# A change to a kernel

A Trainium2 kernel in raw Bass. Each change is traced through the code before it is run; then its result is given, and at the end why.

## The inputs

From the reference program:

~~~python
D_MODEL = 1024
BATCH = 1
SEQ = 512
DEPTH = 2
DEC_BATCH = 1
DEC_SEQ = 256
PAST_LEN = 128
RMS_EPS = 1e-6
HEAD_DIM = 64
NEG_INF = -1e30
A_PATTERNS = ((128, 1), (512, 4), (2048, 16))
A_GROUPS = 3
A_HEADS_PER_GROUP = 4
A_HEADS = A_GROUPS * A_HEADS_PER_GROUP
A_BLOCK = 64
A_IN = 3 * A_HEADS * HEAD_DIM
A_OUT = A_HEADS_PER_GROUP * HEAD_DIM
T5_BUCKETS = 32
T5_MAX_DISTANCE = 1024
B_HEADS = 12
B_Q_RANK = 384
B_KV_RANK = 256
B_NOPE = 64
B_ROPE = 32
B_V = 64
B_IN = B_Q_RANK + B_KV_RANK + B_ROPE
B_OUT = B_HEADS * B_V
B_QBLOCK = 128
ROPE_THETA = 10000.0
EVEN_IN = A_IN + B_IN
EVEN_OUT = A_OUT + B_OUT
GRID_W = 64
C_HEADS = 16
C_WIN_ROWS = 8
C_WIN_COLS = 16
C_COL_BLOCK = 16
C_KEY_COLS = C_COL_BLOCK + C_WIN_COLS
C_IN = 3 * C_HEADS * HEAD_DIM
C_OUT = C_HEADS * HEAD_DIM
N_EXPERTS = 16
EXPERT_FF = 1024
CAPACITY_FACTOR = 2
N_EVEN = (DEPTH + 1) // 2
N_ODD = DEPTH // 2
kernel_name = "hybrid_dilated_mla_natten_ec_moe_encoder"
_drawn_inputs = setup_inputs
def setup_inputs(seed: int = 0) -> dict:
    key = jax.random.key(seed)
    ks = jax.random.split(key, 24)
    def nrm(k, shape, scale):
        return jax.random.normal(k, shape, jnp.float32) * scale
    def gain(k, shape):
        return 1.0 + 0.02 * jax.random.normal(k, shape, jnp.float32)
    return {
        "x_prompt": jax.random.normal(ks[0], (BATCH, SEQ, D_MODEL), jnp.float32),
        "x_sample": jax.random.normal(ks[1], (DEC_BATCH, DEC_SEQ, D_MODEL), jnp.float32),
        "ln_mix_g": gain(ks[2], (DEPTH, D_MODEL)),
        "w_in_even": nrm(ks[3], (N_EVEN, D_MODEL, EVEN_IN), D_MODEL ** -0.5),
        "g_qa": gain(ks[4], (N_EVEN, B_Q_RANK)),
        "w_qb": nrm(ks[5], (N_EVEN, B_Q_RANK, B_HEADS * (B_NOPE + B_ROPE)), B_Q_RANK ** -0.5),
        "g_kva": gain(ks[6], (N_EVEN, B_KV_RANK)),
        "w_kvb": nrm(ks[7], (N_EVEN, B_KV_RANK, B_HEADS * (B_NOPE + B_V)), B_KV_RANK ** -0.5),
        "t5_table": nrm(ks[8], (T5_BUCKETS, A_HEADS), 0.2),
        "w_out_even": nrm(ks[9], (N_EVEN, EVEN_OUT, D_MODEL), EVEN_OUT ** -0.5),
        "w_in_odd": nrm(ks[10], (N_ODD, D_MODEL, C_IN), D_MODEL ** -0.5),
        "rpb": nrm(ks[11], (N_ODD, C_HEADS, 2 * C_WIN_ROWS - 1, 2 * C_WIN_COLS - 1), 0.2),
        "w_out_odd": nrm(ks[12], (N_ODD, C_OUT, D_MODEL), C_OUT ** -0.5),
        "ln_ffn_g": gain(ks[13], (DEPTH, D_MODEL)),
        "router": nrm(ks[14], (DEPTH, D_MODEL, N_EXPERTS), D_MODEL ** -0.5),
        "w_gate": nrm(ks[15], (DEPTH, N_EXPERTS, D_MODEL, EXPERT_FF), D_MODEL ** -0.5),
        "w_up": nrm(ks[16], (DEPTH, N_EXPERTS, D_MODEL, EXPERT_FF), D_MODEL ** -0.5),
        "w_down": nrm(ks[17], (DEPTH, N_EXPERTS, EXPERT_FF, D_MODEL), EXPERT_FF ** -0.5),
        "final_g": gain(ks[18], (D_MODEL,)),
    }
def setup_inputs(seed=0):
    import zlib
    import numpy as np
    out = dict(_drawn_inputs(seed))
    spreads = {}
    factors = {'ln_mix_g': 3.587,
     'g_qa': 7.273,
     'g_kva': 5.216,
     't5_table': 2.775,
     'final_g': 8.403,
     'ln_ffn_g': 5.22}
    for name, (base, spread) in spreads.items():
        noise = np.random.default_rng([zlib.crc32(name.encode()), seed]).standard_normal(out[name].shape)
        drawn = base * np.exp(spread * noise) if base else spread * noise
        out[name] = __import__('jax').numpy.asarray(drawn.astype(out[name].dtype))
    for name, factor in factors.items():
        out[name] = (out[name] * factor).astype(out[name].dtype)
    return out
~~~

## The kernel

This version passes the check below. Parts that the changes do not touch are left out, as marked.

~~~python
from contextlib import ExitStack
import concourse.bass as bass
from concourse import mybir
F32 = mybir.dt.float32
F32R = mybir.dt.float32r
U32 = mybir.dt.uint32
ALU = mybir.AluOpType
ACT = mybir.ActivationFunctionType
AX = mybir.AxisListType
P = 128
D = 1024
DC = D // P
PROMPT, SAMPLE = 512, 256
TOK = PROMPT + SAMPLE
NT = TOK // P
HALF = TOK // 2
HD = 64
EPS = 1e-6
# ... lines 19 to 22 left out
QR, KVR, ROPE = 384, 256, 32
# ... lines 24 to 26 left out
GRID = 64
CB = 16
NB = GRID // CB
C_ROWS, S_ROWS = PROMPT // GRID, SAMPLE // GRID
WIN = 3 * CB
DROWS = 15
NE = 16
FF = 1024
CAP_P, CAP_S = 2 * PROMPT // NE, 2 * SAMPLE // NE
CAP = CAP_P + CAP_S
OROW = AH * (HD + 2)
SLAB = 256
SLOTS = 3
A_BLOCKS = 16
S_AT, S_END = 32, 32 + NE
HIGH = 3.0e38
ARENA = 33920
# ... lines 44 to 47 left out
PARTS = 6
def after(n):
    return n + 3
class Unit:
    def __init__(self, nq, heads, kt, tiles, first_key, tile, last):
        self.nq, self.heads, self.kt, self.tiles = nq, heads, kt, tiles
        self.nk = kt * len(tiles)
        self.first_key = first_key
        self.tile = tile
        self.last = last
# ... lines 58 to 84 left out
    part = ap[:, 0:PROMPT] if t < 4 else ap[:, PROMPT:TOK]
# ... lines 86 to 92 left out
    part = ap[:, 0:PROMPT] if t < NB else ap[:, PROMPT:TOK]
# ... lines 94 to 100 left out
def program(nc, x_in, gains, w_a, w_qb, w_kvb, w_out, w_c, t5, onehot, rpb, router, w_gate, w_up, w_down,
            final_g, ident_in, col_mask, q_table, rope_in, y_out):
    es = ExitStack()
    with es:
        def sb(name, shape, dt=F32):
            return es.enter_context(nc.sbuf_tensor(name, shape, dt))
        def ps(name, shape):
            return es.enter_context(nc.psum_tensor(name, shape, F32))
        def sem(name):
            return es.enter_context(nc.semaphore(name))
# ... lines 111 to 116 left out
        xn_dram = [dram(f"normed_rows{l}", (TOK, D)) for l in range(2)]
        acc_dram = [dram(f"residual_rows{l}", (TOK, D)) for l in range(2)]
        with ExitStack() as shared:
            def part(name, *shape):
# ... lines 121 to 127 left out
        with ExitStack() as shared:
            shared.enter_context(nc.sbuf_tensor("below_hT", [P, NT * D], F32))
            n_hi = part("n_hi", DC, TOK)
            shared.enter_context(nc.sbuf_tensor("below_n_lo", [P, DC * TOK + C_PARTS_AT], F32))
            n_lo = part("n_lo", DC, TOK)
            qk_hi, qk_lo, v_hi, v_lo = (part(f"c_{k}", DC, 2 * P) for k in ("qk_hi", "qk_lo", "v_hi", "v_lo"))
            assert C_PARTS_AT + DC * TOK + 4 * DC * 2 * P <= ARENA - DC * D
        with ExitStack() as shared:
            shared.enter_context(nc.sbuf_tensor("below_arena", [P, NT * D + 2 * DC * TOK], F32))
            wo_hi = part("wo_hi", DC, D)
            shared.enter_context(nc.sbuf_tensor("below_wo_lo", [P, C_PARTS_AT + DC * TOK - DC * D], F32))
            wo_lo = part("wo_lo", DC, D)
            assert C_PARTS_AT + DC * TOK + DC * D <= ARENA - DC * D
        with ExitStack() as shared:
# ... lines 142 to 144 left out
            a_hi = part("a_hi", SLOTS, DC, SLAB)
            assert SLOTS * SLAB == TOK
        x = sb("x", [P, NT, D])
        hT = sb("hT", [P, DC, TOK])
# ... lines 149 to 157 stand in the diff
        rden = sb("rden", [P, 16, AH])
        stat = sb("stat", [P, 5, NT])
        rstd = sb("rstd", [P, 5, NT])
        bstat = sb("bstat", [P, 2, NT])
        brstd = sb("brstd", [P, 2, NT])
        class Carve:
            def __init__(self, at=0):
                self.at = at
# ... lines 166 to 176 left out
        proj_ps = ps("proj_ps", [P, 2, 512])
        score_ps = ps("score_ps", [P, 2, 512])
        pT_ps = ps("pT_ps", [P, 2, 512])
        o_ps = ps("o_ps", [P, 2, 512])
        seeded = []
        def slots(name):
# ... lines 183 to 189 stand in the diff
            eng.wait_ge(ended, 5 * (phases.index(name) + 1))
        settled = sem("settled")
        def settle(eng):
            eng.sem_inc(settled, 1)
        consts_in = sem("consts_in")
        class Norm:
            def __init__(self, name, k):
# ... lines 197 to 221 stand in the diff
                for t in range(NT):
                    act.activation(self.xn[:, t], x[:, t], ACT.Copy, scale=rstd[:, self.k, t:t + 1]).then_inc(norm_scaled, 1)
            def dve_stats(self, dve):
                dve.wait_ge(norm_squares, self.t0 + NT)
# ... lines 226 to 232 stand in the diff
                    for half in range(2):
                        n = self.n0 + 2 * t + half
                        pe.wait_ge(norm_evac, after(n - 2))
                        for c in range(4):
# ... lines 237 to 248 stand in the diff
                dve.wait_ge(consts_in, CONSTS)
                for n in range(2 * NT):
                    t, half = n // 2, n % 2
# ... lines 252 to 266 stand in the diff
                base, rows, row0 = (0, C_ROWS, 2 * t) if t < 4 else (PROMPT, S_ROWS, 2 * (t - 4))
                return [[a[:, 4 * half:4 * half + 4, base:base + NB * rows * CB].rearrange("p k (b r c) -> p k b r c", b=NB, r=rows)[:, :, :, row0 + r]
                         for a in (n_hi, n_lo)] for r in range(P // GRID)]
            def rows(self, n):
                if self.name == "mix0":
                    return [self.scaled_rows[:, n % 2].rearrange("p (c t) -> p c t", c=4)]
                slot = self.scaled_rows[:, n % 2].rearrange("p (c r b w) -> p c r b w", c=4, r=P // GRID, b=NB)
                return [slot[:, :, r] for r in range(P // GRID)]
            def act_hi(self, act, beside):
                for n in range(2 * NT):
                    if n in beside:
                        beside[n](act)
                    act.wait_ge(norm_evac, after(self.n0 + n))
                    for (hi, lo), rows in zip(self.places(n // 2, n % 2), self.rows(n)):
                        last = act.activation(hi, rows, ACT.Copy)
                    last.then_inc(self.hi_made, 1)
# ... lines 283 to 287 left out
        norm_scaled = sem("norm_scaled")
        norm_turned = slots("norm_turned")
        norm_evac = slots("norm_evac")
        rows_stored = sem("rows_stored")
        class Attention:
            def __init__(self, name, carve, bias):
# ... lines 294 to 306 left out
            def pe(self, pe, units, u0, t0, q, k, v, o_sb, beside=None):
                n, tile = len(units), 0
                for j in range(n + 4):
                    if j < n:
                        u = units[j]
                        pe.wait_ge(self.negated if self.bias else self.exped, after(u0 + j - 2))
# ... lines 313 to 422 left out
            def __init__(self, name):
                self.ready = slots(f"{name}_ready")
                self.act_out = slots(f"{name}_act_out")
                self.dve_out = slots(f"{name}_dve_out")
# ... lines 427 to 429 left out
            def pe(self, pe, blocks, h0, first=0):
                for n in range(first, len(blocks)):
                    self.pe_one(pe, blocks, h0, n)
# ... lines 433 to 465 left out
        def copy_to(dst, src, scale=None):
# ... lines 467 to 480 left out
        def cols(a, b, rows=P):
# ... lines 482 to 548 left out
            def split_lo(self, dve, s):
                dve.wait_ge(self.slab_hi, after(s))
                dve.tensor_tensor(a_lo[:, s % SLOTS], self.raw(s), a_hi[:, s % SLOTS].bitcast(F32), ALU.subtract).then_inc(self.slab_lo, 1)
# ... lines 552 to 735 left out
                def step(ins):
                    steps[0] += 1
                    ins.then_inc(self.chain, 1)
                    dve.wait_ge(self.chain, steps[0])
# ... lines 740 to 751 left out
                def step(ins):
                    steps[0] += 1
                    ins.then_inc(self.chain, 1)
                    dve.wait_ge(self.chain, steps[0])
# ... lines 756 to 767 left out
                def step(ins):
                    steps[0] += 1
                    ins.then_inc(self.joining, 1)
                    pool.wait_ge(self.joining, steps[0])
# ... lines 772 to 864 left out
            def sp(self, sp):
                with sp.Fori(1, B_PAIRS) as i:
                    sp.wait_ge(self.proj.ready, after(8 * i - 1))
                    sp.dma_start(self.wq, w_qb[i]).then_inc(self.pair_in, 16)
                    sp.dma_start(self.wkv, w_kvb[i]).then_inc(self.pair_in, 16)
# ... lines 870 to 949 left out
                def beside(d):
                    if d == 0:
                        pe.wait_ge(self.pair_in, 32 * i + 64)
                    self.proj.pe_one(pe, self.blocks(), 4 * i + 4, d)
# ... lines 954 to 995 left out
        class MixerC:
# ... lines 997 to 1055 left out
            def sp_first(self, sp):
                sp.dma_start(self.w, w_c[0]).then_inc(self.w_in, 16)
                sp.dma_start(self.w1, w_c[1]).then_inc(self.w1_in, 16)
# ... lines 1059 to 1071 left out
            def sp(self, sp):
                with sp.Fori(0, C_PAIRS // 2 - 1) as c:
                    self.sp_couple(sp, c)
                self.sp_couple(sp, C_PAIRS // 2 - 1, last=True)
# ... lines 1076 to 1078 left out
            def split_lo(self, pool, n, hi, dst, src=None):
                pool.wait_ge(self.w_hi, after(n))
                pool.tensor_tensor(dst[:], self.w if src is None else src, hi[:].bitcast(F32), ALU.subtract).then_inc(self.w_lo, 1)
# ... lines 1082 to 1107 left out
            def pool(self, pool):
                pool.wait_ge(self.mask_in, 16)
                with pool.Fori(0, C_PAIRS // 2 - 1) as c:
                    self.pool_couple(pool, c)
                self.pool_couple(pool, C_PAIRS // 2 - 1, last=True)
# ... lines 1113 to 1117 left out
            def pe_pair(self, pe, c, par, last=False):
# ... lines 1119 to 1121 left out
                def beside(d):
                    if d == 0:
                        pe.wait_ge(self.w_lo, after(3 * c + 2 + 2 * par))
                    self.proj.pe_one(pe, blocks, h0, d)
# ... lines 1126 to 1160 left out
            def dve_early(self, dve):
                dve.memset(self.q, 0.0).then_inc(self.zeroed, 1)
            def dve(self, dve):
# ... lines 1164 to 1171 left out
                with dve.Fori(0, C_PAIRS // 2 - 1) as c:
                    attend(c, 0, self.proj.dve_beside(dve, copies, 6 * c + 4))
                    attend(c, 1, self.proj.dve_beside(dve, copies, 6 * c + 6))
                    self.proj.out(dve, 1, copies, 6 * c + 6, first=4)
# ... lines 1176 to 1229 stand in the diff
                self.work = c(PROMPT)
# ... lines 1231 to 1293 stand in the diff
        gateT = sb("gateT", [P, 2 * NE])
        class Experts:
            def __init__(self):
                n = "moe"
# ... lines 1298 to 1330 left out
            def hi(self, run, i):
                half, slot = divmod(self.part_slot(run, i), PARTS // 2)
                return w_hi[half][:, slot]
            def lo(self, run, i):
                return w_lo[self.raw_slot(run, i)][:]
            def load(self, sp, run, e, i, first=False):
                m, s = i // NS, i % NS
                src = (w_gate, w_up, w_down)[m].rearrange("l e k n -> (l e) k n")[e - (m == 2)]
                if not first:
                    sp.wait_ge(self.used, after(self.number(run, e, i) - RAW))
                slot = self.raw_slot(run, i)
                sp.dma_start(self.raw[:, slot], src[s * SL * P:(s + 1) * SL * P, :].rearrange("(c p) n -> p c n", p=P)
                             ).then_inc(self.w_in[slot], 16)
            def sp_first(self, l):
                def f(sp):
                    for i in range(2 * NS):
                        self.load(sp, "first", NE * l, i, first=(l == 0))
                    for i in range(NS):
                        self.load(sp, "step", NE * l + 1, i, first=(l == 0))
                return f
            def sp(self, l):
                def f(sp):
# ... lines 1353 to 1358 left out
                    for s in range(NS):
                        slot = self.raw_slot("step", s)
                        sp.wait_ge(self.used, after(self.number("step", e1, s) - RAW))
# ... lines 1362 to 1364 left out
            def act_split_early(self, l):
                def f(act):
                    act.wait_ge(rows_stored, 16 * 2 * NT * (l + 1))
                    for i in range(PARTS):
                        self.split_hi(act, "first", NE * l, i)
                return f
            def pool_split_early(self, l):
                return lambda pool: [self.split_lo(pool, "first", NE * l, i) for i in range(PARTS)]
# ... lines 1373 to 1379 left out
            def split_lo(self, dve, run, e, i):
                dve.wait_ge(self.w_hi, after(self.number(run, e, i)))
                dve.tensor_tensor(self.lo(run, i), self.raw[:, self.raw_slot(run, i)], self.hi(run, i).bitcast(F32),
                                  ALU.subtract).then_inc(self.w_lo, 1)
# ... lines 1384 to 1491 left out
            def dve_x_lo(self, dve, e):
                dve.wait_ge(self.x_hi, after(e))
                dve.tensor_tensor(x_lo[:], self.xeT, x_hi[:].bitcast(F32), ALU.subtract).then_inc(self.x_lo, 1)
            def dve_h_lo(self, dve, e):
                dve.wait_ge(self.h_hi, after(e))
                dve.tensor_tensor(h_lo[:].rearrange("p (b c) t -> p b (c t)", b=2), o_ps[:, :, 0:4 * CAP],
                                  h_hi[:].bitcast(F32).rearrange("p (b c) t -> p b (c t)", b=2), ALU.subtract).then_inc(self.h_lo, 1)
            def dve_hid(self, dve, run, e):
                dve.wait_ge(self.silued, after(e))
                dve.wait_ge(self.used, after(self.number(run, e, 2 * NS - 1)))
                dve.wait_ge(self.h_turned, after(e - 1))
                dve.tensor_tensor(self.hid[:CAP, :], self.silu[:CAP, :], score_ps[:CAP].rearrange("p b n -> p (b n)"),
                                  ALU.mult).then_inc(self.hidden, 1)
# ... lines 1505 to 1542 left out
            def scatter(self, pool, l, e):
# ... lines 1544 to 1547 left out
                pool.indirect_dma_start(acc_dram[l], bass.IndirectOffsetOnAxis(self.scatter_idx[:CAP, :], 0),
                                        self.y[:CAP, :], None, compute_op=ALU.add).then_inc(self.scattered, 16)
            def pool(self, l):
                def f(pool):
# ... lines 1552 to 1555 left out
                        self.gather(pool, l, e + 1)
                        self.scatter(pool, l, e - 1)
                    self.scatter(pool, l, e1 - 2)
                    self.scatter(pool, l, e1 - 1)
# ... lines 1560 to 1569 stand in the diff
        final_gain = fc(D)
        y_sb = fc(NT, D)
        final_in, final_y, final_stored = sem("final_gain_in"), sem("final_y"), sem("final_stored")
        def run(eng, steps):
            for n in phases:
                for f in steps.get(n, ()):
                    f(eng)
                if n != "final":
                    end_phase(eng, n)
        block = es.enter_context(nc.Block())
        @block.sync
        def _(sp):
# ... lines 1582 to 1587 left out
            def load_x(sp):
                load_tiles(sp, x_in)
                sp.dma_start(ident[:], ident_in).then_inc(consts_in, 16)
                sp.dma_start(gcol[:], gains).then_inc(consts_in, 16)
                sp.dma_start(router_sb[:], router).then_inc(consts_in, 16)
                mix_a.sp_early(sp)
                mix_c.windows(sp)
            def reload_x(l, name):
# ... lines 1596 to 1616 stand in the diff
                for t in range(NT):
# ... lines 1618 to 1642 stand in the diff
            def final_dve(dve):
                final.dve_stats(dve)
                dve.wait_ge(final_in, 16)
# ... lines 1646 to 1659 stand in the diff
        n = np.abs(rel)
        large = 8 + (np.log(np.maximum(n, 1) / 8) / np.log(1024 / 8) * 8).astype(np.int32)
        return np.where(rel > 0, 16, 0) + np.where(n < 8, n, np.minimum(large, 15))
    onehot = np.zeros((33, 1024), np.float32)
    for at, n, zero, kind in ((0, 512, 255, 0), (512, 256, 127, 1), (768, 256, 127, 2)):
# ... lines 1665 to 1676 left out
    for first, j, deltas in ((0, 0, (0, 1)), (2, 1, (-1, 0, 1)), (5, 3, (-1, 0))):
# ... lines 1678 to 1687 left out
    scale = np.float32(96 ** -0.5)
# ... lines 1689 to 1691 left out
def kernel(x_prompt, x_sample, ln_mix_g, w_in_even, g_qa, w_qb, g_kva, w_kvb, t5_table, w_out_even,
# ... lines 1693 to 1697 left out
    def rows(w):
        return a(w).reshape(-1, P, w.shape[-1]).transpose(1, 0, 2)
    def column(g):
        return a(g).reshape(-1, P).T
# ... lines 1702 to 1712 left out
    wc = np.concatenate([wc_v, wc_qk], axis=1).reshape(3 * C_PAIRS // 2, P, DC, 2 * P)
    rpb_wide = np.zeros((2 * C_PAIRS, DROWS, 64), a(rpb).dtype)
    rpb_wide[:, :, 16:47] = a(rpb)[0]
# ... lines 1716 to 1722 stand in the diff
        "w_out": np.stack([rows(a(w_out_even)[0]), rows(a(w_out_odd)[0])]),
        "w_c": wc,
        "t5": a(t5_table),
# ... lines 1726 to 1740 left out
~~~

## The check

Each version is built for the chip and then run in the instruction-level simulator with its race detector on. The run must end, and the outputs must be finite and agree with the reference within bounds. A version can fail by a data race, a semaphore race, a deadlock, NaN or inf, wrong values, a read of memory that it has not written, or a refusal by the build. The simulator fills memory that was never written with NaN and refuses most reads of bytes that still belong to an earlier tile.

## Change 1, to the kernel above

~~~diff
--- before.py
+++ after.py
@@ -149,9 +149,9 @@
         aT = sb("aT", [P, DC, TOK])
         arena = sb("arena", [P, ARENA])
         ident = sb("ident", [P, P])
-        gcol = sb("gcol", [P, 37])
+        gcol = sb("gcol", [P, 38])
         g_of = {"mix0": gcol[:, 0:8], "ffn0": gcol[:, 8:16], "mix1": gcol[:, 16:24], "ffn1": gcol[:, 24:32]}
-        gq, gkv = gcol[:, 32:35], gcol[:, 35:37]
+        gq, gkv, eps = gcol[:, 32:35], gcol[:, 35:37], gcol[:, 37:38]
         router_sb = sb("router_sb", [P, 2, DC, NE])
         nmax = sb("nmax", [P, 16, AH])
         den = sb("den", [P, 16, AH])
@@ -183,7 +183,7 @@
             s = sem(name)
             seeded.append(s)
             return s
-        phases = ["mix0", "a", "b", "out0", "ffn0", "route0", "moe0", "mix1", "c", "out1", "ffn1", "route1", "moe1", "final"]
+        phases = ["mix0", "a", "b", "mid0", "moe0", "mix1", "c", "mid1", "moe1", "final"]
         ended = sem("ended")
         def end_phase(eng, name):
             eng.drain().then_inc(ended, 1)
@@ -197,25 +197,22 @@
                 self.name, self.k = name, k
                 c = Carve(ARENA - 8 * D)
                 self.xn = c(NT, D)
-                self.junk = Carve(DC * D)(D) if name.startswith("ffn") else c(D)
+                self.junk = c(D)
                 self.split = name in ("mix0", "mix1")
                 if self.split:
                     self.scaled_rows = c(2, 512)
                     self.hi_made = sem(f"norm_hi_made_{name}")
-                self.reloads = ("mix0", "mix1", "final").index(name) + 1 if name in ("mix0", "mix1", "final") else 0
+                self.reloads = k + 1
                 self.t0, self.n0 = NT * k, 2 * NT * k
             def act_squares(self, act):
                 for t in range(NT):
-                    if self.reloads and t % 2 == 0:
+                    if t % 2 == 0:
                         act.wait_ge(x_loaded[t // 2], 16 * self.reloads)
-                    if not self.reloads:
-                        act.wait_ge(out_added, after(2 * NT * (self.k // 2) + NT + t))
                     if t:
                         act.wait_ge(norm_squares, self.t0 + t)
                     act.activation(self.junk, x[:, t], ACT.Square, accum_out=stat[:, self.k, t:t + 1]).then_inc(norm_squares, 1)
             def act(self, act):
-                if self.reloads:
-                    self.act_squares(act)
+                self.act_squares(act)
                 act.wait_ge(norm_mean, self.k + 1)
                 act.activation(rstd[:, self.k], rstd[:, self.k], ACT.Sqrt).then_inc(norm_root, 1)
                 act.wait_ge(norm_rstd, self.k + 1)
@@ -226,7 +223,7 @@
                 dve.tensor_scalar(rstd[:, self.k], stat[:, self.k], 1.0 / D, EPS, ALU.mult, ALU.add).then_inc(norm_mean, 1)
                 dve.wait_ge(norm_root, self.k + 1)
                 dve.reciprocal(rstd[:, self.k], rstd[:, self.k]).then_inc(norm_rstd, 1)
-            def pe(self, pe, beside=None):
+            def pe(self, pe):
                 pe.wait_ge(consts_in, CONSTS)
                 for t in range(NT):
                     pe.wait_ge(norm_scaled, self.t0 + t + 1)
@@ -237,12 +234,6 @@
                             k = 4 * half + c
                             last = pe.transpose(proj_ps[:, half, c * P:(c + 1) * P], self.xn[:, t, k * P:(k + 1) * P], ident[:])
                         last.then_inc(norm_turned, 1)
-                    if beside and t:
-                        pe.wait_ge(norm_evac, after(self.n0 + 2 * t - 1))
-                        beside(pe, t - 1)
-                if beside:
-                    pe.wait_ge(norm_evac, after(self.n0 + 2 * NT - 1))
-                    beside(pe, NT - 1)
             def dve(self, dve):
                 self.dve_stats(dve)
                 g = g_of[self.name]
@@ -252,15 +243,11 @@
                     dve.wait_ge(norm_turned, after(self.n0 + n))
                     gg = g[:, 4 * half:4 * half + 4]
                     src = proj_ps[:, half].rearrange("p (c t) -> p c t", c=4)
-                    if self.split:
-                        slot = self.scaled_rows[:, n % 2].rearrange("p (c t) -> p c t", c=4)
-                        dve.tensor_tensor(slot, src, gg.unsqueeze(2).to_broadcast([P, 4, P]), ALU.mult).then_inc(norm_evac, 1)
-                        dve.wait_ge(self.hi_made, n + 1)
-                        for (hi, lo), rows in zip(self.places(t, half), self.rows(n)):
-                            last = dve.tensor_tensor(lo, rows, hi.bitcast(F32), ALU.subtract)
-                        continue
-                    dve.tensor_tensor(hT[:, 4 * half:4 * half + 4, t * P:(t + 1) * P], src,
-                                      gg.unsqueeze(2).to_broadcast([P, 4, P]), ALU.mult).then_inc(norm_evac, 1)
+                    slot = self.scaled_rows[:, n % 2].rearrange("p (c t) -> p c t", c=4)
+                    dve.tensor_tensor(slot, src, gg.unsqueeze(2).to_broadcast([P, 4, P]), ALU.mult).then_inc(norm_evac, 1)
+                    dve.wait_ge(self.hi_made, n + 1)
+                    for (hi, lo), rows in zip(self.places(t, half), self.rows(n)):
+                        last = dve.tensor_tensor(lo, rows, hi.bitcast(F32), ALU.subtract)
             def places(self, t, half):
                 if self.name == "mix0":
                     return [[a[:, 4 * half:4 * half + 4, t * P:(t + 1) * P] for a in (n_hi, n_lo)]]
@@ -1176,54 +1163,16 @@
                 c = C_PAIRS // 2 - 1
                 attend(c, 0, self.proj.dve_beside(dve, copies, 6 * c + 4))
                 attend(c, 1)
-        class OutProject:
+        class Middle:
             def __init__(self, l):
                 self.l = l
                 self.w = Carve(ARENA - DC * D)(DC, D)
                 a = [(aT[:, :, t * P:(t + 1) * P], n_hi[:, :, t * P:(t + 1) * P], n_lo[:, :, t * P:(t + 1) * P]) for t in range(NT)]
                 w = lambda h, c: tuple(m[:, c:c + DC // 2, h * 512:(h + 1) * 512] for m in (self.w, wo_hi, wo_lo))
-                self.pieces = [a[0], w(0, 0), w(0, DC // 2), *a[1:], w(1, 0), w(1, DC // 2)]
-            def sp(self, sp):
-                sp.dma_start(self.w, w_out[self.l]).then_inc(out_w_in, 16)
-            def pe(self, pe):
-                for n in range(2 * NT):
-                    t, half = n % NT, n // NT
-                    pe.wait_ge(out_added, after(2 * NT * self.l + n - 2))
-                    for c in range(DC):
-                        if c % (DC // 2) == 0:
-                            first = c == 0 and t == 0
-                            done = (2 if first else 3 + t) if half == 0 else len(self.pieces) - first
-                            pe.wait_ge(out_lo, len(self.pieces) * self.l + done)
-                        for k, (a, w) in enumerate(((n_hi, wo_hi), (n_lo, wo_hi), (n_hi, wo_lo))):
-                            last = pe.matmul(proj_ps[:, n % 2], a[:, c, t * P:(t + 1) * P], w[:, c, half * 512:(half + 1) * 512],
-                                             start=(c == 0 and k == 0), stop=(c == DC - 1 and k == 2))
-                    last.then_inc(out_ready, 1)
-            def act(self, act):
-                act.wait_ge(out_w_in, 16 * (self.l + 1))
-                for raw, hi, _ in self.pieces:
-                    act.activation(hi, raw, ACT.Copy).then_inc(out_hi, 1)
-            def split_lo(self, dve, i):
-                raw, hi, lo = self.pieces[i]
-                dve.wait_ge(out_hi, len(self.pieces) * self.l + i + 1)
-                dve.tensor_tensor(lo, raw, hi.bitcast(F32), ALU.subtract).then_inc(out_lo, 1)
-            def dve(self, dve):
-                for i in (0, 1, 2):
-                    self.split_lo(dve, i)
-                for n in range(2 * NT):
-                    t, half = n % NT, n // NT
-                    for i in {0: (3, 4), 1: (5,), 2: (6,), 3: (7, 8), 4: (9,)}.get(n, ()):
-                        self.split_lo(dve, i)
-                    dve.wait_ge(out_ready, after(2 * NT * self.l + n))
-                    xs = x[:, t, half * 512:(half + 1) * 512]
-                    dve.tensor_tensor(xs, xs, proj_ps[:, n % 2], ALU.add).then_inc(out_added, 1)
-        out_hi, out_lo = sem("out_hi"), sem("out_lo")
-        out_w_in = sem("out_w_in")
-        out_ready = slots("out_ready")
-        out_added = slots("out_added")
-        class Route:
-            def __init__(self, l):
-                self.l = l
-                c = Carve(3 * DC * FF)
+                self.pieces = [a[0], w(0, 0), w(0, DC // 2), w(1, 0), w(1, DC // 2), *a[1:]]
+                self.xn = Carve(ARENA - 8 * D)(NT, D)
+                c = Carve(ARENA - 2 * D)
+                self.junk = c(D)
                 self.z = c(NT, NE)
                 self.z2 = c(NT, NE)
                 self.m = c(NT)
@@ -1231,63 +1180,196 @@
                 self.vals = c(CAP_P)
                 self.idx = c(CAP_P).bitcast(U32)
                 self.idx_f = c(CAP_P)
+                self.stat, self.rstd = stat[:, 3 + l], rstd[:, 3 + l]
                 self.idxT = idxT[:, NE * l:NE * l + NE]
                 self.gateT = gateT[:, NE * l:NE * l + NE]
+                self.parts = ((0, 4, 0, NE, CAP_P, PROMPT), (4, NT, S_AT, S_END, CAP_S, SAMPLE))
+            def sp_weights(self, sp):
+                sp.dma_start(self.w, w_out[self.l]).then_inc(out_w_in, 16)
+            def store_x(self, sp, t):
+                sp.wait_ge(out_added, after(2 * (NT * self.l + t) + 1))
+                sp.dma_start(acc_dram[self.l][t * P:(t + 1) * P], x[:, t]).then_inc(rows_stored, 16)
+            def store_normed(self, sp, t):
+                sp.wait_ge(mid_scaled, NT * self.l + t + 1)
+                sp.dma_start(xn_dram[self.l][t * P:(t + 1) * P], self.xn[:, t]).then_inc(rows_stored, 16)
+            def sp(self, sp):
+                for t in range(NT):
+                    self.store_x(sp, t)
+                    if t:
+                        self.store_normed(sp, t - 1)
+                sp.wait_ge(out_ready, after(2 * NT * self.l + 2 * NT - 1))
+                self.store_normed(sp, NT - 1)
+                experts.sp_first(self.l)(sp)
+                sp.wait_ge(rows_stored, 16 * 2 * NT * (self.l + 1))
+            def pe_out(self, pe, t, half):
+                n = 2 * t + half
+                pe.wait_ge(out_added, after(2 * NT * self.l + n - 2))
+                for c in range(DC):
+                    if c % (DC // 2) == 0 and (t == 0 or half == 0):
+                        done = 2 + 2 * half + c // (DC // 2) if t == 0 else 5 + t
+                        pe.wait_ge(out_lo, len(self.pieces) * self.l + done)
+                    for k, (a, w) in enumerate(((n_hi, wo_hi), (n_lo, wo_hi), (n_hi, wo_lo))):
+                        last = pe.matmul(proj_ps[:, half], a[:, c, t * P:(t + 1) * P], w[:, c, half * 512:(half + 1) * 512],
+                                         start=(c == 0 and k == 0), stop=(c == DC - 1 and k == 2))
+                last.then_inc(out_ready, 1)
+            def pe_turn(self, pe, t):
+                pe.wait_ge(mid_scaled, NT * self.l + t + 1)
+                for half in range(2):
+                    pe.wait_ge(mid_evac, after(2 * (NT * self.l + t) + half - 2))
+                    for c in range(4):
+                        k = 4 * half + c
+                        last = pe.transpose(score_ps[:, half, c * P:(c + 1) * P], self.xn[:, t, k * P:(k + 1) * P], ident[:])
+                    last.then_inc(mid_turned, 1)
             def pe_logits(self, pe, t):
+                pe.wait_ge(mid_evac, after(2 * (NT * self.l + t) + 1))
                 for c in range(DC):
-                    last = pe.matmul(pT_ps[:, 0, t * NE:(t + 1) * NE], hT[:, c, t * P:(t + 1) * P], router_sb[:, self.l, c],
+                    last = pe.matmul(pT_ps[:, t // 4, t * NE:(t + 1) * NE], hT[:, c, t * P:(t + 1) * P], router_sb[:, self.l, c],
                                      start=(c == 0), stop=(c == DC - 1))
                 last.then_inc(route_logits, 1)
-            def pe(self, pe):
-                pe.wait_ge(route_aff, self.l + 1)
-                for t in range(NT):
-                    last = pe.transpose(score_ps[:NE, t // 4, (t % 4) * P:(t % 4 + 1) * P], self.z[:, t], ident[:])
+            def pe_affinities(self, pe, part):
+                pe.wait_ge(route_aff, 2 * self.l + part + 1)
+                for t in range(*self.parts[part][0:2]):
+                    last = pe.transpose(o_ps[:NE, part, t % 4 * P:(t % 4 + 1) * P], self.z[:, t], ident[:])
                 last.then_inc(route_turned, 1)
+            def pe_lists(self, pe):
                 pe.wait_ge(route_chosen, self.l + 1)
                 pe.transpose(proj_ps[:CAP_P, 1, 0:S_END], self.idx_f[:S_END, :], ident[:S_END, :S_END])
                 pe.transpose(proj_ps[:CAP_P, 1, S_END:2 * S_END], self.vals[:S_END, :], ident[:S_END, :S_END]).then_inc(route_lists, 1)
+            def pe(self, pe):
+                for t in range(NT):
+                    self.pe_out(pe, t, 0)
+                    if t == 5:
+                        self.pe_turn(pe, 4)
+                        self.pe_affinities(pe, 0)
+                    elif t >= 2:
+                        self.pe_logits(pe, t - 2)
+                    if t == 4:
+                        self.pe_turn(pe, 3)
+                    self.pe_out(pe, t, 1)
+                    if 1 <= t <= 3:
+                        self.pe_turn(pe, t - 1)
+                    elif t >= 4:
+                        self.pe_logits(pe, t - 1)
+                self.pe_turn(pe, 5)
+                self.pe_logits(pe, 5)
+                self.pe_affinities(pe, 1)
+                self.pe_lists(pe)
+            def act_split_hi(self, act):
+                act.wait_ge(out_w_in, 16 * (self.l + 1))
+                for raw, hi, _ in self.pieces:
+                    act.activation(hi, raw, ACT.Copy).then_inc(out_hi, 1)
+            def act_root(self, act, t):
+                act.wait_ge(out_added, after(2 * (NT * self.l + t) + 1))
+                act.activation(self.junk, x[:, t], ACT.Square, accum_out=self.stat[:, t:t + 1]).then_inc(mid_squared, 1)
+                act.wait_ge(mid_squared, NT * self.l + t + 1)
+                act.activation(self.rstd[:, t:t + 1], self.stat[:, t:t + 1], ACT.Sqrt, scale=1.0 / D, bias=eps).then_inc(mid_root, 1)
+            def act_scale(self, act, t):
+                act.wait_ge(mid_rstd, NT * self.l + t + 1)
+                act.activation(self.xn[:, t], x[:, t], ACT.Copy, scale=self.rstd[:, t:t + 1]).then_inc(mid_scaled, 1)
+            def act_exp(self, act, part):
+                n = slice(*self.parts[part][0:2])
+                act.wait_ge(route_shifted, 2 * self.l + part + 1)
+                act.activation(self.z2[:, n], self.z2[:, n], ACT.Exp).then_inc(route_exped, 1)
             def act(self, act):
-                act.wait_ge(route_exped, 2 * self.l + 1)
-                act.activation(self.z2, self.z2, ACT.Exp).then_inc(route_exped, 1)
-            def dve(self, dve):
-                steps = [0]
-                def step(ins):
-                    steps[0] += 1
-                    ins.then_inc(route_chain, 1)
-                    dve.wait_ge(route_chain, steps[0] + STEPS * self.l)
-                dve.wait_ge(route_logits, NT * (self.l + 1))
-                z = pT_ps[:, 0, 0:NT * NE].rearrange("p (t e) -> p t e", e=NE)
-                wide_m = self.m.unsqueeze(2).to_broadcast([P, NT, NE])
-                dve.memset(self.work[:S_END, :], -2.0)
-                dve.memset(self.vals[:S_END, :], 0.0)
-                step(dve.memset(self.idx_f[:S_END, :], 0.0))
-                step(dve.tensor_reduce(self.m, z, AX.X, ALU.max))
-                dve.tensor_tensor(self.z2, z, wide_m, ALU.subtract).then_inc(route_exped, 1)
-                dve.wait_ge(route_exped, 2 * self.l + 2)
-                step(dve.tensor_reduce(self.m, self.z2, AX.X, ALU.add))
-                step(dve.reciprocal(self.m, self.m))
-                dve.tensor_tensor(self.z, self.z2, wide_m, ALU.mult).then_inc(route_aff, 1)
-                dve.wait_ge(route_turned, self.l + 1)
-                step(dve.tensor_copy(self.work[:NE, :], score_ps[:NE, 0]))
-                step(dve.tensor_copy(self.work[S_AT:S_END, 0:SAMPLE], score_ps[:NE, 1, 0:SAMPLE]))
-                for r in range(0, CAP_P, 8):
-                    rows = S_END if r < CAP_S else NE
-                    left = self.work[:rows, :]
-                    step(dve.max(self.vals[:rows, r:r + 8], left))
-                    step(dve.max_index(self.idx[:rows, r:r + 8], self.vals[:rows, r:r + 8], left))
-                    if r + 8 < CAP_P:
-                        step(dve.match_replace(left, self.vals[:rows, r:r + 8], left, -1.0))
-                dve.tensor_copy(self.idx_f[:S_AT, 0:CAP_S], self.idx[:S_AT, 0:CAP_S])
-                dve.tensor_copy(self.idx_f[:NE, CAP_S:CAP_P], self.idx[:NE, CAP_S:CAP_P])
+                self.act_split_hi(act)
+                for t in range(NT):
+                    self.act_root(act, t)
+                    self.act_scale(act, t)
+                    if t == 4:
+                        self.act_exp(act, 0)
+                self.act_exp(act, 1)
+            def dve_split_lo(self, dve, i):
+                raw, hi, lo = self.pieces[i]
+                dve.wait_ge(out_hi, len(self.pieces) * self.l + i + 1)
+                dve.tensor_tensor(lo, raw, hi.bitcast(F32), ALU.subtract).then_inc(out_lo, 1)
+            def dve_add(self, dve, t, half):
+                dve.wait_ge(out_ready, after(2 * (NT * self.l + t) + half))
+                xs = x[:, t, half * 512:(half + 1) * 512]
+                dve.tensor_tensor(xs, xs, proj_ps[:, half], ALU.add).then_inc(out_added, 1)
+            def dve_invert(self, dve, t):
+                dve.wait_ge(mid_root, NT * self.l + t + 1)
+                dve.reciprocal(self.rstd[:, t:t + 1], self.rstd[:, t:t + 1]).then_inc(mid_rstd, 1)
+            def dve_turned(self, dve, t):
+                g = g_of[f"ffn{self.l}"]
+                for half in range(2):
+                    dve.wait_ge(mid_turned, after(2 * (NT * self.l + t) + half))
+                    dve.tensor_tensor(hT[:, 4 * half:4 * half + 4, t * P:(t + 1) * P], score_ps[:, half].rearrange("p (c t) -> p c t", c=4),
+                                      g[:, 4 * half:4 * half + 4].unsqueeze(2).to_broadcast([P, 4, P]), ALU.mult).then_inc(mid_evac, 1)
+            def step(self, dve, ins):
+                self.steps += 1
+                ins.then_inc(route_chain, 1)
+                dve.wait_ge(route_chain, self.steps + STEPS * self.l)
+            def dve_affinities(self, dve, part):
+                t0, t1 = self.parts[part][0:2]
+                n = slice(t0, t1)
+                dve.wait_ge(route_logits, NT * self.l + t1)
+                z = pT_ps[:, part, t0 * NE:t1 * NE].rearrange("p (t e) -> p t e", e=NE)
+                wide_m = self.m[:, n].unsqueeze(2).to_broadcast([P, t1 - t0, NE])
+                self.step(dve, dve.tensor_reduce(self.m[:, n], z, AX.X, ALU.max))
+                dve.tensor_tensor(self.z2[:, n], z, wide_m, ALU.subtract).then_inc(route_shifted, 1)
+                dve.wait_ge(route_exped, 2 * self.l + part + 1)
+                self.step(dve, dve.tensor_reduce(self.m[:, n], self.z2[:, n], AX.X, ALU.add))
+                self.step(dve, dve.reciprocal(self.m[:, n], self.m[:, n]))
+                dve.tensor_tensor(self.z[:, n], self.z2[:, n], wide_m, ALU.mult).then_inc(route_aff, 1)
+            def dve_work(self, dve, part):
+                at, end, _, width = self.parts[part][2:]
+                dve.wait_ge(route_turned, 2 * self.l + part + 1)
+                self.step(dve, dve.tensor_copy(self.work[at:end, 0:width], o_ps[:NE, part, 0:width]))
+            def dve_top(self, dve, part, rounds):
+                at, end, cap, width = self.parts[part][2:]
+                left = self.work[at:end, 0:width]
+                for r in rounds:
+                    vals = self.vals[at:end, 8 * r:8 * r + 8]
+                    self.step(dve, dve.max(vals, left))
+                    self.step(dve, dve.max_index(self.idx[at:end, 8 * r:8 * r + 8], vals, left))
+                    if 8 * r + 8 < cap:
+                        self.step(dve, dve.match_replace(left, vals, left, -1.0))
+            def dve_lists(self, dve):
+                dve.tensor_copy(self.idx_f[:NE, :], self.idx[:NE, :])
                 dve.tensor_scalar(self.idx_f[S_AT:S_END, 0:CAP_S], self.idx[S_AT:S_END, 0:CAP_S], float(PROMPT), None,
                                   ALU.add).then_inc(route_chosen, 1)
                 dve.wait_ge(route_lists, self.l + 1)
                 for lists, at in ((self.idxT, 0), (self.gateT, S_END)):
                     dve.tensor_copy(lists[:CAP_P, :], proj_ps[:CAP_P, 1, at:at + NE])
                     dve.tensor_copy(lists[CAP_P:CAP, :], proj_ps[:CAP_S, 1, at + S_AT:at + S_END]).then_inc(route_lists_out, 1)
-                assert steps[0] == STEPS
-        STEPS = 5 + 3 * (CAP_P // 8)
-        route_logits, route_exped, route_aff = sem("route_logits"), sem("route_exped"), sem("route_aff")
+            def dve(self, dve):
+                self.steps = 0
+                for i in range(6):
+                    self.dve_split_lo(dve, i)
+                self.step(dve, dve.memset(self.vals[:S_END, :], 0.0))
+                self.step(dve, dve.memset(self.idx_f[:S_END, :], 0.0))
+                for t in range(NT):
+                    self.dve_add(dve, t, 0)
+                    if t == 4:
+                        self.dve_turned(dve, 3)
+                    if t == 5:
+                        self.dve_turned(dve, 4)
+                        self.dve_work(dve, 0)
+                        self.dve_top(dve, 0, range(0, 2))
+                    self.dve_add(dve, t, 1)
+                    if t < 4:
+                        self.dve_split_lo(dve, 6 + t)
+                    self.dve_invert(dve, t)
+                    if 1 <= t <= 3:
+                        self.dve_turned(dve, t - 1)
+                    if t == 4:
+                        self.dve_affinities(dve, 0)
+                self.dve_turned(dve, 5)
+                self.dve_top(dve, 0, range(2, 4))
+                self.dve_affinities(dve, 1)
+                self.dve_work(dve, 1)
+                self.dve_top(dve, 1, range(CAP_S // 8))
+                self.dve_top(dve, 0, range(4, CAP_P // 8))
+                self.dve_lists(dve)
+                assert self.steps == STEPS
+        out_hi, out_lo = sem("out_hi"), sem("out_lo")
+        out_w_in = sem("out_w_in")
+        out_ready = slots("out_ready")
+        out_added = slots("out_added")
+        mid_squared, mid_root, mid_rstd, mid_scaled = sem("mid_squared"), sem("mid_root"), sem("mid_rstd"), sem("mid_scaled")
+        mid_turned, mid_evac = slots("mid_turned"), slots("mid_evac")
+        STEPS = 10 + 3 * (CAP_P // 8) - 1 + 3 * (CAP_S // 8) - 1
+        route_logits, route_shifted, route_exped, route_aff = sem("route_logits"), sem("route_shifted"), sem("route_exped"), sem("route_aff")
         route_turned, route_chosen, route_lists = sem("route_turned"), sem("route_chosen"), sem("route_lists")
         route_chain, route_lists_out = sem("route_chain"), sem("route_lists_out")
         idxT = sb("idxT", [P, 2 * NE], U32)
@@ -1560,10 +1642,9 @@
                     pool.wait_ge(self.scattered, 16 * e1)
                 return f
         CONSTS = 48
-        norms = {n: Norm(n, k) for k, n in enumerate(("mix0", "ffn0", "mix1", "ffn1", "final"))}
+        norms = {n: Norm(n, k) for k, n in enumerate(("mix0", "mix1", "final"))}
         mix_a, mix_b, mix_c = MixerA(), MixerB(), MixerC()
-        outs = [OutProject(l) for l in range(2)]
-        routes = [Route(l) for l in range(2)]
+        mids = [Middle(l) for l in range(2)]
         experts = Experts()
         final = norms["final"]
         fc = Carve(8 * D)
@@ -1596,21 +1677,6 @@
                 def f(sp):
                     load_tiles(sp, acc_dram[l])
                 return f
-            def store_rows(l):
-                def f(sp):
-                    nm = norms[f"ffn{l}"]
-                    for t in range(NT):
-                        sp.wait_ge(norm_scaled, nm.t0 + t + 1)
-                        sp.dma_start(xn_dram[l][t * P:(t + 1) * P], nm.xn[:, t]).then_inc(rows_stored, 16)
-                    experts.sp_first(l)(sp)
-                    sp.wait_ge(rows_stored, 16 * 2 * NT * (l + 1))
-                return f
-            def store_x(l):
-                def f(sp):
-                    for t in range(NT):
-                        sp.wait_ge(out_added, after(2 * NT * l + NT + t))
-                        sp.dma_start(acc_dram[l][t * P:(t + 1) * P], x[:, t]).then_inc(rows_stored, 16)
-                return f
             def a_stores_landed(sp):
                 mix_a.stored(sp, sum(mix_a.tiles(g) for g in range(GROUPS)))
             def store_y(sp):
@@ -1618,25 +1684,23 @@
                     sp.wait_ge(final_y, t + 1)
                     sp.dma_start(y_out[t * P:(t + 1) * P], y_sb[:, t]).then_inc(final_stored, 16)
                 sp.wait_ge(final_stored, 16 * NT)
-            run(sp, {"mix0": [load_x], "a": [mix_a.sp, a_stores_landed], "b": [mix_b.sp_early, mix_a.join_sp, outs[0].sp, mix_b.sp],
-                     "out0": [store_x(0)], "ffn0": [store_rows(0)], "moe0": [experts.sp(0)],
-                     "mix1": [reload_x(0, "mix1"), mix_c.sp_first, mix_c.sp_early], "c": [outs[1].sp, mix_c.sp],
-                     "out1": [store_x(1)], "ffn1": [store_rows(1)], "moe1": [experts.sp(1)],
+            run(sp, {"mix0": [load_x], "a": [mix_a.sp, a_stores_landed], "b": [mix_b.sp_early, mix_a.join_sp, mids[0].sp_weights, mix_b.sp],
+                     "mid0": [mids[0].sp], "moe0": [experts.sp(0)],
+                     "mix1": [reload_x(0, "mix1"), mix_c.sp_first, mix_c.sp_early], "c": [mids[1].sp_weights, mix_c.sp],
+                     "mid1": [mids[1].sp], "moe1": [experts.sp(1)],
                      "final": [reload_x(1, "final"),
                                lambda sp: sp.dma_start(final_gain, final_g.to_broadcast([P, D])).then_inc(final_in, 16),
                                store_y]})
         @block.tensor
         def _(pe):
-            run(pe, {"mix0": [norms["mix0"].pe], "a": [mix_a.pe], "b": [mix_b.pe], "out0": [outs[0].pe],
-                     "ffn0": [lambda pe: norms["ffn0"].pe(pe, routes[0].pe_logits)], "route0": [routes[0].pe], "moe0": [experts.pe(0)],
-                     "mix1": [norms["mix1"].pe], "c": [mix_c.pe], "out1": [outs[1].pe],
-                     "ffn1": [lambda pe: norms["ffn1"].pe(pe, routes[1].pe_logits)], "route1": [routes[1].pe], "moe1": [experts.pe(1)]})
+            run(pe, {"mix0": [norms["mix0"].pe], "a": [mix_a.pe], "b": [mix_b.pe], "mid0": [mids[0].pe], "moe0": [experts.pe(0)],
+                     "mix1": [norms["mix1"].pe], "c": [mix_c.pe], "mid1": [mids[1].pe], "moe1": [experts.pe(1)]})
         @block.scalar
         def _(act):
             run(act, {"mix0": [norms["mix0"].act, lambda act: norms["mix0"].act_hi(act, {})], "a": [mix_a.act], "b": [mix_b.act],
-                      "out0": [outs[0].act, norms["ffn0"].act_squares], "ffn0": [norms["ffn0"].act, experts.act_split_early(0)], "route0": [routes[0].act], "moe0": [experts.act(0)],
+                      "mid0": [mids[0].act, experts.act_split_early(0)], "moe0": [experts.act(0)],
                       "mix1": [norms["mix1"].act, lambda act: norms["mix1"].act_hi(act, {1: mix_c.act_early_v, 4: mix_c.act_early_qk})], "c": [mix_c.act],
-                      "out1": [outs[1].act, norms["ffn1"].act_squares], "ffn1": [norms["ffn1"].act, experts.act_split_early(1)], "route1": [routes[1].act], "moe1": [experts.act(1)],
+                      "mid1": [mids[1].act, experts.act_split_early(1)], "moe1": [experts.act(1)],
                       "final": [final.act]})
         @block.vector
         def _(dve):
@@ -1646,14 +1710,12 @@
                 for t in range(NT):
                     dve.wait_ge(norm_scaled, final.t0 + t + 1)
                     dve.tensor_tensor(y_sb[:, t], final.xn[:, t], final_gain, ALU.mult).then_inc(final_y, 1)
-            run(dve, {"mix0": [mix_a.dve_early, norms["mix0"].dve], "a": [mix_a.dve], "b": [mix_b.dve], "out0": [outs[0].dve],
-                      "ffn0": [norms["ffn0"].dve], "route0": [routes[0].dve], "moe0": [experts.dve(0)],
-                      "mix1": [mix_c.dve_early, norms["mix1"].dve], "c": [mix_c.dve], "out1": [outs[1].dve],
-                      "ffn1": [norms["ffn1"].dve], "route1": [routes[1].dve], "moe1": [experts.dve(1)],
+            run(dve, {"mix0": [mix_a.dve_early, norms["mix0"].dve], "a": [mix_a.dve], "b": [mix_b.dve], "mid0": [mids[0].dve], "moe0": [experts.dve(0)],
+                      "mix1": [mix_c.dve_early, norms["mix1"].dve], "c": [mix_c.dve], "mid1": [mids[1].dve], "moe1": [experts.dve(1)],
                       "final": [final_dve]})
         @block.gpsimd
         def _(pool):
-            run(pool, {"mix0": [mix_a.pool_first], "a": [mix_a.pool_zero, mix_b.latent_pool], "b": [mix_a.merge_pool], "ffn0": [experts.pool_split_early(0)], "ffn1": [experts.pool_split_early(1)], "moe0": [experts.pool(0)], "mix1": [mix_c.pool_early], "c": [mix_c.pool], "moe1": [experts.pool(1)]})
+            run(pool, {"mix0": [mix_a.pool_first], "a": [mix_a.pool_zero, mix_b.latent_pool], "b": [mix_a.merge_pool], "mid0": [experts.pool_split_early(0)], "mid1": [experts.pool_split_early(1)], "moe0": [experts.pool(0)], "mix1": [mix_c.pool_early], "c": [mix_c.pool], "moe1": [experts.pool(1)]})
 def shape_constants():
     import numpy as np
     def bucket(rel):
@@ -1716,7 +1778,7 @@
     arrays = {
         "x_in": np.concatenate([a(x_prompt).reshape(-1, D), a(x_sample).reshape(-1, D)]),
         "gains": np.concatenate([column(ln_mix_g[0]), column(ln_ffn_g[0]), column(ln_mix_g[1]), column(ln_ffn_g[1]),
-                                 column(g_qa[0]), column(g_kva[0])], axis=1),
+                                 column(g_qa[0]), column(g_kva[0]), np.full((P, 1), EPS, np.float32)], axis=1),
         "w_a": np.stack([rows(w) for w in slabs]),
         "w_qb_pairs": qb.transpose(2, 1, 0, 3),
         "w_kvb_pairs": kvb,
~~~

### Trace

**Step 1. Inventory in diff order.**
- `gcol` grows 37 to 38 columns; `eps` is column 37.
- `phases` goes from 14 to 10 names.
- `Norm` loses its ffn cases: `junk`, `reloads = k + 1`, `act_squares`, `pe` without `beside`, `dve` always split.
- `OutProject` and `Route` become `Middle`: carves at ARENA-8D and ARENA-2D; banks of `proj_ps`, `score_ps`, `pT_ps`, `o_ps`; semaphores `mid_*` and `route_shifted`; new `STEPS`.
- `norms` has three entries; `mids` replaces `outs` and `routes`; SP stores move into `Middle.sp`.
- The engine tables change, and `gains` gets an EPS column.

**Step 2. Norm numbering.** Now k = 0, 1, 2. `reloads` gives 1, 2, 3, the old values. `norm_mean`, `norm_root` and `norm_rstd` wait for k+1 with one increment per norm. t0 = 0, 6, 12 and n0 = 0, 12, and each norm makes 6 scales; PE and DVE skip the n part in final, as nothing follows. `stat` has 5 rows: 0..2 here, 3+l = 3, 4 in `Middle`. The numbers agree.

**Step 3. `eps`.** Host columns are 4·8+3+2+1 = 38. ACT uses it as a [P,1] bias in `Sqrt`; the Trainium skill's ScalarE page allows a per-partition pointer there. Does ACT see it loaded? DVE waits `consts_in` in mix0, and every engine waits `ended` before mid0. Ordered.

**Step 4. Arena overlaps.** D = 1024 and ARENA = 33920. `self.w` is 25728..33920. `xn` is 25728..31872, `junk` 31872..32896, and then 96+96+6+512+64+64+64 = 902 words, ending at 33798. All of these lie on raw weights. Who still reads `w`? ACT reads pieces 1..4 and DVE subtracts pieces 1..4. The DVE memsets of `vals` and `idx_f` come after `dve_split_lo(5)`, which waited `out_hi` for 6, so the ACT reads are complete. The DVE reads precede on a strict FIFO, and the skill's VectorE page says a next op that is not held may start earlier. Could the memset overtake a read? Split 4 is followed by split 5 and then `memset(vals)`; an in-order pipeline reads element streams in order, so the write trails those reads.
ACT's first `junk` write waits `out_added` for n=1. That add waited `out_ready` n=1, and PE `pe_out(0,1)` waited `out_lo` 4 and 5, which covers w pieces 1..4. Closed by a semaphore chain.

**Step 5. Piece counts.** Ten pieces: a0, four w, a1..a5. For t=0, done is 2, 3 for half 0 and 4, 5 for half 1: a0+w(0,0), w(0,4), w(1,0), w(1,4). For t=3, done = 8, and a3 is index 7. For t=5, done = 10, index 9, split at DVE t=3. Correct.

**Step 6. `hT` over `n_hi`.** `below_hT` is NT*D words and x has the same size, so `n_hi` lies on `hT`. Does `dve_turned(t)` overwrite `n_hi` tile t too soon? It waits `mid_turned`, whose transposes follow `pe_out(t,1)` on PE, and DVE already waited that tile's `out_ready`. The DVE subtraction that reads `n_hi` of tile t fed `out_lo`, which that matmul awaited. Other tiles use other columns. No clash.

**Step 7. Order across engines, first trips.** DVE t=0: adds n=0, 1, then split 6, then `dve_invert(0)` waits `mid_root` 1. ACT gives it after all ten hi copies and `out_added` n=1. ACT `act_scale(0)` waits `mid_rstd` 1. PE: out(0,0), out(0,1), out(1,0), out(1,1), turn(0). `pe_out(1,0)` wants `out_added` n=0 and `out_lo` 6, both already due. DVE t=1 adds n=2, 3, inverts, and then takes turned(0). PE t=2: out(2,0), logits(0) waiting for evac n=1. No circle.

**Step 8. Middle and last trips.** PE t=4: out(4,0), logits(2), turn(3), out(4,1), logits(3). DVE t=4: add, turned(3), add, invert(4), affinities(0), which waits `route_logits` 4: logits 0..3, all issued. ACT t=4: root, scale, `act_exp(0)` on `route_shifted` 1. DVE sends this before it waits `route_exped` 1.
PE t=5: out(5,0), turn(4), affinities(0) on `route_aff` 1, out(5,1), logits(4). DVE t=5: add, turned(4), work(0), two rounds, add, invert(5). Then turn(5) waits `mid_scaled` 6, which comes from invert(5); logits(5), affinities(1) and lists follow. Turns and logits each occur once for 0..5. Everything proceeds.

**Step 9. PSUM banks.** `proj_ps[half]` waits the add of n-2, which is the same bank. `score_ps[half]` waits evac n-2. Logits t<4 use pT bank 0 and t=4, 5 bank 1; DVE reads bank 0 after tile 3, while PE goes on only in bank 1. Does `start` for tile 1 hurt tile 0's columns? The PSUM page says that only bits are cleared, and tile 0 is finished. `o_ps` banks go by part. `pe_lists` writes `proj_ps` bank 1 after `route_chosen`, later than the last add. No bank meeting.

**Step 10. Lists and the step count.** Top rounds for part 0 are 0..1, 2..3, 4..7 = 8; for part 1, 4 rounds on partitions 32..48. Steps: 2 memsets + 6 affinity + 2 work = 10, plus 23 and 11, total 44. `STEPS` = 10+24-1+12-1 = 44, so the assert holds. Reads before writes? `work[0:16]` gets 512 columns and `work[32:48]` gets 256, exactly what is scanned. `vals` and `idx_f` are zeroed over 48 partitions before the transposes; `idx[:16]` is full and `idx[32:48, 0:32]` is full. Partition 16..31 of `idx` is no longer read. RAW pairs on DVE go through `step`; z2 passes through ACT and back with semaphores.

**Step 11. ACT hazards.** `junk` and `stat` rewrites follow the `mid_squared` wait, and `Sqrt` reads `stat` after it. `reciprocal` waits `mid_root`; scale waits `mid_rstd`. Nothing is left unordered.

**Step 12. SP and the early expert split.** Stores wait `out_added` 2t+1 and `mid_scaled` t+1; 12 per layer, so 16·12·(l+1) is a full total. Raw loads start after `out_ready` n=11, when `wo_hi`, `n_lo` and `wo_lo` are dead. Could they reach `xn` or the new scratch? The layout of `raw`, `w_hi` and `w_lo` is left out. Three matrices of DC*FF words come to 24576, and the old route scratch began at `Carve(3 * DC * FF)`; the printed lines show no overlap with 25728 upwards. `act_split_early` follows `act_exp(1)`, hence all `hT` reads for logits and the stores of x, as it waits `rows_stored`. Pool waits `w_hi`.

**Step 13. Removed waits.** Each `out_added` user uses the new 2t+half numbering; `route_lists_out` still gets 2 per layer. `mid_turned` and `mid_evac` come from `slots`, so the `after` offset is matched. `Middle` names `experts` only when run.

**Step 14. Weighing.** No fault was found. The riskiest access is the scratch and `xn` written over the raw `w`, closed by `pe.wait_ge(out_lo, len(self.pieces) * self.l + done)` ahead of `out_ready`, and for the memsets by `dve.wait_ge(out_hi, ...)`. What remains uncertain is the unseen expert layout. The forecast is a pass.

Verdict before the run: it passes the check (chance of passing: 85 in 100).

### Result

The version failed with a data race.

~~~text
RaceCondition: Single-core race (core 0)
WRITE(arena) without proper synchronization with prior op READ(arena) which is DVE instruction #637, but this WRITE is only synchronized with DVE instructions through #632.
Prior Instruction I-9631 : DVE TensorTensor wait:S[out_hi]>=5 out=[dt.float32r@wo_lo_set+4608:[[8192, 128], [1024, 4], [1, 512]]] in=[dt.float32@arena_set+30336:[[33920, 128], [1024, 4], [1, 512]], dt.float32@wo_hi_set+4608:[[8192, 128], [1024, 4], [1, 512]]] op=AluOpType.subtract  update:S[out_lo]++1
Current Instruction I-9634 : DVE Memset out=[dt.float32@arena_set+33606:[[33920, 48], [1, 64]]] mode=Const constant=0  update:S[route_chain]++1
~~~

## Trying a fix

The write is I-9634, `dve.memset(self.vals[:S_END, :], 0.0)`, at arena word 33606: 31872 plus 1024 junk, 192, 6 and 512. The read is I-9631, `dve_split_lo(dve, 4)`, waiting `out_hi` for 5; its start is 25728 + 4·1024 + 512 = 30336, and its last row spans 33408..33920. Both are DVE instructions, and nothing between them awaits #637: the later `out_hi` wait covers only ACT's reads. Step 4 trusted program order. The change set this off by moving the memsets into the phase that splits `w` and their scratch onto the words of `w`. DVE must wait for its own five `out_lo` increments of the layer before the memsets. One wait there also covers `idx_f` and all later DVE scratch writes; the PE wait on `out_lo` reaches DVE only later, through `out_ready`.

~~~diff
--- before.py
+++ after.py
@@ -1337,4 +1337,5 @@
                 for i in range(6):
                     self.dve_split_lo(dve, i)
+                dve.wait_ge(out_lo, len(self.pieces) * self.l + 5)
                 self.step(dve, dve.memset(self.vals[:S_END, :], 0.0))
                 self.step(dve, dve.memset(self.idx_f[:S_END, :], 0.0))
~~~

The wait counts splits 0..4, after 10 from layer 0 when `l` is 1. DVE has issued six splits by then, so it cannot block, and `STEPS` stays 44. Later writes to `m`, `z`, `work` and `idx` lie behind it; ACT's scratch writes follow `out_added`, which already reaches those reads through PE. Other DVE reuse goes through `step` or an ACT or PE reply. The unseen expert layout could still hide a second race. Chance of passing: 86 in 100.

The patched version passed the check.

The pass confirms that this wait closes the reported race, and the check found no second fault behind it; the patched version was not run on a chip. It cures the fault and gives up only the overlap of the memsets with split 4. "DVE must wait for its own five `out_lo` increments" is too strong: with the memsets behind `self.dve_add(dve, 0, 1)`, its `out_ready` wait reaches the same reads through PE. That placement was not run.

## Why change 1 failed

The rule comes from the message: the checker does not take Vector queue order as ordering a later write after an earlier read; a wait that reaches the read's completion, or an explicit drain, has to stand between them.

In the passing kernel `Route` carved its scratch from `3 * DC * FF` = 24576 up to 25478, below `self.w`, and its memsets ran in `route0`, after `out0` and `ffn0` had ended with `eng.drain()` and the wait on `ended`.

Whether a chip would be harmed is unclear. The Trainium skill's VectorE page measures stale read-after-write and says that one intervening op removes it. The pair here is a write after a read, and split 5 does intervene.

The trace in hindsight. Step 4 went wrong. It found the right overlap and even asked whether the memset could overtake the read, then closed with "an in-order pipeline reads element streams in order, so the write trails those reads". No printed line states that; it is issue order taken as completion order. The kernel itself showed the need: `step` puts a wait on `route_chain` behind each dependent DVE instruction, and `act_root` waits on `mid_squared` before its own next instruction. Looking for a DVE wait that reaches its own splits before the two memsets would have found none.

Step 11's "Nothing is left unordered" speaks of ACT's accesses, where it holds, and does not examine this DVE pair. Step 14 names `dve.wait_ge(out_hi, ...)` as protecting the memsets, but that wait covers only ACT's reads of the raw weights. The other chain in step 4, for ACT's `junk`, does hold: PE waits `out_lo` for 5 before `out_ready` of n=1. The address sum to 33798 and the count of 44 steps are right.

To carry over. When a change moves scratch onto words that the same engine still reads in the same phase, with no drain between the reads and the later writes, look for a wait that reaches the completion of those reads, directly or through another engine. A wait on a counter that does not follow from them, or Vector queue order, does not satisfy this checker.
